# A change to a kernel

A Trainium2 kernel in Tile. Each change is traced through the code before it is run; then its result is given, and at the end why.

## The inputs

From the reference program:

~~~python
D_MODEL = 1024
BATCH = 1
SEQ = 256
DEPTH = 2
GRID_W = 64
CTX_LEN = 256
CONV_DIM = 256
CONV_GROUPS = 4
CONV_K = 3
POOL_DIM = 256
POOL_WINDOWS = (2, 4, 8, 16)
N_POOL = 4
POOL_GROUP_DIM = POOL_DIM // N_POOL
HEAD_DIM = 64
GQA_HEADS = 4
GQA_KV_HEADS = 2
GQA_DIM = GQA_HEADS * HEAD_DIM
GQA_SCALE = HEAD_DIM ** -0.5
MLA_HEADS = 4
MLA_NOPE_DIM = 64
MLA_ROPE_DIM = 32
MLA_QK_DIM = MLA_NOPE_DIM + MLA_ROPE_DIM
MLA_V_DIM = 64
MLA_Q_RANK = 256
MLA_KV_RANK = 128
MLA_DIM = MLA_HEADS * MLA_V_DIM
MLA_SCALE = MLA_QK_DIM ** -0.5
IN_LAYOUT = (("conv", 3 * CONV_DIM), ("pool", POOL_DIM), ("gqa_q", GQA_HEADS * HEAD_DIM),
             ("gqa_kv", 2 * GQA_KV_HEADS * HEAD_DIM), ("mla_q", MLA_Q_RANK), ("mla_kv", MLA_KV_RANK),
             ("mla_kr", MLA_ROPE_DIM))
D_IN = 3 * CONV_DIM + POOL_DIM + GQA_HEADS * HEAD_DIM + 2 * GQA_KV_HEADS * HEAD_DIM + MLA_Q_RANK + MLA_KV_RANK + MLA_ROPE_DIM
D_MIX = CONV_DIM + POOL_DIM + GQA_DIM + MLA_DIM
TOP_K = 2
~~~

The reference program's inputs, by name, type and shape:

~~~text
x: float32 [1, 256, 1024]
c: float32 [1, 1024]
ctx: float32 [1, 256, 1024]
c_ctx: float32 [1024]
w_mod: float32 [2, 1024, 6144]
b_mod: float32 [2, 6144]
norm1: float32 [2, 1024]
norm2: float32 [2, 1024]
w_in: float32 [2, 1024, 1952]
conv_w: float32 [2, 3, 256]
w_pool: float32 [2, 4, 64, 64]
pool_scale: float32 [2, 256]
gqa_q_norm: float32 [2, 64]
gqa_k_norm: float32 [2, 64]
mla_q_norm: float32 [2, 256]
mla_kv_norm: float32 [2, 128]
mla_w_uq: float32 [2, 256, 384]
mla_w_uk: float32 [2, 128, 256]
mla_w_uv: float32 [2, 128, 256]
mla_qk_q_norm: float32 [2, 96]
mla_qk_k_norm: float32 [2, 96]
w_out: float32 [2, 1024, 1024]
w_router: float32 [1024, 16]
b_router: float32 [16]
w_gate: float32 [2, 16, 1024, 1024]
w_up: float32 [2, 16, 1024, 1024]
w_down: float32 [2, 16, 1024, 1024]
~~~

## The kernel

This version passes the check below. Parts that the changes do not touch are left out, as marked.

~~~python
from contextlib import ExitStack
import numpy as np
import concourse.bass as bass
import concourse.tile as tile
from concourse import mybir
from concourse.bass import ds
from concourse._compat import with_exitstack
F32 = mybir.dt.float32
I32 = mybir.dt.int32
FR = mybir.dt.float32r
BF = mybir.dt.bfloat16
AF = mybir.ActivationFunctionType
ALU = mybir.AluOpType
AX = mybir.AxisListType
PSUM = bass.MemoryType.PSUM
ET = mybir.EngineType
D = 1024
EPS = 1e-6
GRID_W = 64
NE = 16
UNIT = 4096
NU = 11
BIG = 1e30
MAGIC = float(0x5F3759DF - 2 ** 31)
C_ID = 0
C_TRI = 128
C_IT = 256
C_GC, C_GS, C_MC, C_MS = 384, 448, 512, 544
C_RC = 576
C_E16 = 1088
C_E4 = 1104
C_II = 1108
C_AV = 1124
C_SW = 1132
C_PG = 1140
C_DT = 1144
C_W = 1400
def const_table():
    return np.stack([const_layer(0), const_layer(1)])
def const_layer(layer):
    c = np.zeros((128, C_W), np.float32)
    p = np.arange(128)
    c[:, C_ID:C_ID + 128] = np.eye(128, dtype=np.float32)
    c[:, C_TRI:C_TRI + 128] = (p[:, None] < p[None, :])
    c[:, C_IT:C_IT + 128] = -(p % (64 if layer else 32))[None, :]
    tok = np.arange(256)
    row = (tok // GRID_W).astype(np.float32)
    col = (tok % GRID_W).astype(np.float32)
    for rot, oc, os_ in ((64, C_GC, C_GS), (32, C_MC, C_MS)):
        n = rot // 4
        inv = np.power(np.float32(10000.0), -np.arange(n, dtype=np.float32) / np.float32(n)).astype(np.float32)
        ang = np.concatenate([row[:, None] * inv, col[:, None] * inv], axis=-1).astype(np.float32)
        for o, f in ((oc, np.cos), (os_, np.sin)):
            t = f(ang).astype(np.float32).reshape(2, 128, rot // 2)
            c[:, o:o + rot] = t.transpose(1, 0, 2).reshape(128, rot)
    t = np.arange(256)
    for ch in range(2):
        for half in range(2):
            w = (2, 4, 8, 16)[2 * ch + half]
            cnt = np.clip(t + w // 2, 0, 256) - np.clip(t - w // 2, 0, 256)
            c[64 * half:64 * half + 64, C_RC + 256 * ch:C_RC + 256 * ch + 256] = (1.0 / cnt)[None, :]
    c[:, C_E16:C_E16 + 16] = (16 - np.arange(16))[None, :]
    c[:, C_E4:C_E4 + 4] = (4 - np.arange(4))[None, :]
    c[:, C_II:C_II + 16] = (64 if layer else 32) * np.arange(16)[None, :]
    for i in range(4):
        for k in range(2):
            c[:, C_AV + 2 * i + k] = 128 * i + p + 1 if layer else 2 * (128 * i + p) + k + 1
    c[:, C_SW:C_SW + 6] = 1.0 / 64
    c[:, C_SW + 6] = 1.0 / 256
    c[:, C_SW + 7] = 1.0 / 128
    c[:, C_PG] = p // 32
    c[:, C_PG + 1] = p // 32 - 4
    if layer:
        c[:, C_DT:C_DT + 256] = 1 + np.arange(256)[None, :]
    else:
        c[:, C_DT:C_DT + 256] = 4096 + 128 * np.arange(256)[None, :] + (p - p // 32 + 4)[:, None]
    return c
ROLES = [
    dict(SM=0, PP=1, HT=2, HL=9, ZA=3, CV=4, CT=5, QQ=6, KK=7, A=(8, 4), B=(8, 10), O=(2, 10), BC=(4, 3),
         ring=[8, 9, 1, 7, 6, 4, 2, 10, 5, 3, 0]),
# ... lines 81 to 83 left out
DEPTH = 4
@with_exitstack
def dit_moe_kernel(ctx: ExitStack, tc, x, c, cctx_tok, c_ctx, w_mod, b_mod, norm1, norm2, w_in, conv_w, w_pool,
# ... lines 87 to 89 left out
    V, S, PE, G, SP = nc.vector, nc.scalar, nc.tensor, nc.gpsimd, nc.sync
    pool = ctx.enter_context(tc.tile_pool(name="main", bufs=1))
    dram = ctx.enter_context(tc.tile_pool(name="dram", bufs=1, space=bass.MemoryType.DRAM))
    psum = ctx.enter_context(tc.tile_pool(name="psum", bufs=1, space=PSUM))
    units = [pool.tile([128, UNIT], F32, name=f"u{i}", tag=f"u{i}") for i in range(NU)]
    x0 = pool.tile([128, 2, D], F32, name="x0")
    x1 = [pool.tile([128, D], F32, name=f"x{k + 2}", tag=f"x{k + 2}") for k in range(2)]
    gen = [0]
    def fresh(u, dt):
        gen[0] += 1
        units[u] = pool.tile([128, UNIT], dt, name=f"u{u}_{gen[0]}", tag=f"u{u}")
        return units[u]
    def fresh_x(k, dt):
        gen[0] += 1
        x1[k] = pool.tile([128, D], dt, name=f"x{k + 2}_{gen[0]}", tag=f"x{k + 2}")
        return x1[k]
    def X(i):
        return x0[:, i] if i < 2 else x1[i - 2]
    ident = pool.tile([128, 128], F32, name="ident")
    st = pool.tile([128, 64], F32, name="st")
    ab = pool.tile([128, 2, 2, 8], F32, name="ab")
    W = pool.tile([128, 3712], F32, name="W")
    wuq = W[:, 2688:3456].rearrange("p (k n) -> p k n", k=2)
    m_dram = dram.tile([2, 2, 6 * D], F32, name="m_dram")
    h2d = dram.tile([512 * 4, 256], F32, name="h2d")
    yd = dram.tile([4096 + 256 * 128, 256], F32, name="yd")
    hd = dram.tile([16 * 128, 256], F32, name="hd")
    def bank(tag="b", name="ps"):
        return psum.tile([128, 512], F32, name=name, tag=tag, bufs={"b": 2, "c": 2, "t": 2, "o": 1, "mod": 1}[tag])
    turn = [0]
    def bank2(name="ps"):
        turn[0] += 1
        return bank("bc"[turn[0] % 2], name=name)
    def bcast_row(src, n):
        return bass.AP(tensor=src.tensor, offset=src.offset, ap=[[0, 128], [1, n]])
    def rsqrt(y, v, hv, t):
        V.tensor_scalar(t.bitcast(I32), v.bitcast(I32), 1, None, op0=ALU.logical_shift_right)
        V.tensor_scalar(y.bitcast(I32), t.bitcast(I32), -1.0, MAGIC, op0=ALU.mult, op1=ALU.add)
        V.tensor_scalar(hv, v, 0.5, None, op0=ALU.mult)
        for _ in range(3):
            V.tensor_tensor(t, y, y, op=ALU.mult)
            V.tensor_tensor(t, t, hv, op=ALU.mult)
            V.scalar_tensor_tensor(y, t, 1.5, y, op0=ALU.subtract, op1=ALU.mult)
    def rsqrt1(y, v, hv, t):
        V.tensor_scalar(t.bitcast(I32), v.bitcast(I32), 1, None, op0=ALU.logical_shift_right)
        V.tensor_scalar(y.bitcast(I32), t.bitcast(I32), -1.0, MAGIC, op0=ALU.mult, op1=ALU.add)
        V.tensor_scalar(hv, v, 0.5, None, op0=ALU.mult)
        for _ in range(3):
            V.scalar_tensor_tensor(t, y, hv, y, op0=ALU.mult, op1=ALU.mult)
            V.scalar_tensor_tensor(y, t, 1.5, y, op0=ALU.subtract, op1=ALU.mult)
    def stats(i, n=1):
        return st[:, i:i + n]
    ctx.enter_context(tc.manual_schedule(engines={ET.SP}))
    big = []
    def big_load(dst, src):
        i = SP.dma_start(dst, src)
        if len(big) >= DEPTH:
            tc.add_manual_dep(i.ins, big[-DEPTH].ins.name,
                              mybir.DependencyInfo(mybir.DependencyClass.Sync, mybir.DependencyReason.DATA),
                              reason="bounded number of loads in flight")
        big.append(i)
    def cond(craw, sc):
        SP.dma_start(craw[:, 0], c.rearrange("o (p j) -> p (o j)", j=8))
        SP.dma_start(craw[:, 1], c_ctx.rearrange("(p j) -> p j", j=8))
        V.memset(sc, 0.0)
        for v in range(2):
            S.activation(sc[:, :, v], craw[:, v], AF.Silu)
        return sc
    def cond_at(a, b):
        return cond(W[:, a:a + 16].rearrange("p (v j) -> p v j", v=2), W[:, b:b + 256].rearrange("p (j m) -> p j m", j=8))
    sc0 = cond_at(3328, 3456)
    S.dma_start(ident, cst[0, :, C_ID:C_ID + 128])
    def mod_range(L, cc, stage, ureg, sc, after=None):
# ... lines 163 to 179 left out
        V.tensor_tensor(m, ps, m, op=ALU.add)
# ... lines 181 to 192 left out
    def mod_bc(dst, L, v, q):
        G.dma_start(dst, bcast_row(m_dram[L, v, 1024 * q:1024 * q + 1024], 1024))
    def layer_consts(L):
        R = ROLES[L]
        SM = units[R["SM"]]
        o = [C_W]
        def sm(n):
            a = SM[:, o[0]:o[0] + n]
            o[0] += n
            assert o[0] <= UNIT
            return a
        k = {}
        CS = k["CS"] = SM[:, 0:C_W]
# ... lines 206 to 240 left out
        CS, gg, gm, Cg, Sg, Cm, Sm = (K[n] for n in ("CS", "gg", "gm", "Cg", "Sg", "Cm", "Sm"))
# ... lines 242 to 257 left out
    def load_win(L, which, h):
        R = ROLES[L]
        wv = w_in[L].rearrange("(j p) n -> p j n", p=128)
        lo = (1024 if which == "A" else 0) + 512 * h
        n = min(512, 1952 - lo)
        t = units[R[which][h]][:, 0:8 * n].rearrange("p (j n) -> p j n", j=8)
        for q in range(2):
            big_load(t[:, 4 * q:4 * q + 4], wv[:, 4 * q:4 * q + 4, lo:lo + n])
        return t
    def attn_layer(L, K, win_a, mid, prefetch, combine):
        last = L == 1
        R = ROLES[L]
        strm = [0, 0, 1, 1]
        CS = K["CS"]
        nlat = 1 if last else 2
        NQ = 256 * nlat
# ... lines 274 to 277 left out
        XH = [W[:, 0:1024], W[:, 1024:2048]]
        order = [0, 1] if last else [1, 0]
        def split(h, l, src, eng):
            i = S.copy(h, src)
            eng.tensor_tensor(l, src, h.bitcast(F32), op=ALU.subtract)
            return i
        wring, slot = [], [0]
        def set_ring(ts):
            wring[:] = [t.rearrange("p (q n) -> p q n", q=2) for t in ts]
# ... lines 287 to 289 left out
        def follow(i, before):
            if before is not None:
                tc.add_manual_dep(i.ins, before.ins.name,
                                  mybir.DependencyInfo(mybir.DependencyClass.NoSync, mybir.DependencyReason.SCHED_ONLY),
                                  reason="the first stream goes ahead")
        def wslot(src):
            k = slot[0] % len(wring)
            slot[0] += 1
            n = int(np.prod(src.shape[1:]))
            h, l = (wring[k][:, q, 0:n] for q in range(2))
            if len(src.shape) == 3:
                h, l = (a_.rearrange("p (j n) -> p j n", j=src.shape[1]) for a_ in (h, l))
            i = split(h, l, src, V)
            if last and slot[0] <= 4:
                follow(i, combine.after)
            return h, l
# ... lines 306 to 333 left out
        if not last:
            set_ring([fresh_x(k, FR) for k in range(2)])
            early = [wslot(win_a[0][:, j, 0:512]) for j in range(2)]
            for j in range(8):
                for s in order:
                    o_ = raw[:, j, 256 * s:256 * s + 256]
                    A, B = ab[:, 1, s, j:j + 1], ab[:, 0, s, j:j + 1]
# ... lines 341 to 345 left out
        def mm3(ps, xh, xl, yh, yl, first, end):
            PE.matmul(ps, xh, yh, start=first, stop=False)
            PE.matmul(ps, xh, yl, start=False, stop=False)
            PE.matmul(ps, xl, yh, start=False, stop=end)
        if last:
            ZL = units[R["ZA"]][:, 0:2 * 928].rearrange("p (t n) -> p t n", t=2)
            ZC = units[R["ZA"]][:, 1856:1856 + 832].rearrange("p (t n) -> p t n", t=2)
        else:
            ZL = units[R["ZA"]][:, 0:4 * 928].rearrange("p (t n) -> p t n", t=4)
        def zp(s, a, b):
            if last and s == 1:
                lo = a - 256 if a < 512 else a - 512
                return ZC[:, 0:2, lo:lo + b - a]
            return ZL[:, 2 * s:2 * s + 2, a:b]
        def za(i, a, b):
            return zp(i // 2, a, b)[:, i % 2]
        QQ, KK = units[R["QQ"]], units[R["KK"]]
        QG = QQ[:, 0:2 * NQ].rearrange("p (k t) -> p k t", k=2)
        KG = QQ[:, 2 * NQ:2 * NQ + 512]
        QM = QQ[:, 2 * NQ + 512:6 * NQ + 512].rearrange("p (h t) -> p h t", h=4)
        if last:
            KM = QQ[:, 2048:4096].rearrange("p (h t) -> p h t", h=4)
            VM = units[R["ZA"]][:, 2688:3712].rearrange("p (t n) -> p t n", t=4)
        else:
            KM = KK[:, 0:2048].rearrange("p (h t) -> p h t", h=4)
            VM = KK[:, 2048:3072].rearrange("p (t n) -> p t n", t=4)
        PPu = units[R["PP"]]
        QKM = PPu[:, 0:1536].rearrange("p (t h d) -> p t h d", t=2, d=96)
        KM2 = PPu[:, 1536:3072].rearrange("p (t h d) -> p t h d", t=2, d=96)
        QN = PPu[:, 3072:3840].rearrange("p (t h d) -> p t h d", t=2, d=64)
        MT = W[:, 0:768].rearrange("p (k t c) -> p k t c", k=3, t=2)
        SQ = W[:, 768:1536].rearrange("p (t h d) -> p t h d", t=2, d=64)
# ... lines 378 to 380 left out
        def proj(tiles, seg, tags):
            kvonly = last and tiles[0] >= 2
            lo, hi = [(256, 512), (160, 416)][seg] if kvonly else [(0, 512), (0, 416)][seg]
            pss = [bank(t_) for t_ in tags]
            for j in range(8):
                wh, wl = early.pop(0) if early else wslot(win_a[seg][:, j, lo:hi])
                for i, ps in zip(tiles, pss):
                    ti = slice(128 * i, 128 * i + 128)
                    mm3(ps[:, 0:hi - lo], HTh[:, j, ti], HTl[:, j, ti], wh, wl, j == 0, j == 7)
            for i, ps in zip(tiles, pss):
                evac(i, seg, ps[:, 96:256] if kvonly and seg else ps)
# ... lines 392 to 532 left out
        TC = 256 * nlat
        ns = nlat
        CT = units[R["CT"]][:, 0:8 * TC].rearrange("p (k t) -> p k t", k=8)
        o = [8 * TC if last else 0]
        def cv(n):
            a = units[R["CV"]][:, o[0]:o[0] + n]
            o[0] += n
            return a
# ... lines 541 to 544 left out
        def sv(a):
            return a.rearrange("p (s t) -> p s t", s=ns)
# ... lines 547 to 549 left out
        def zt(ch):
            ps = bank("b")
            for jq in range(2):
                wh, wl = wslot(win_b[ch // 4][:, 4 * jq:4 * jq + 4, 128 * (ch % 4):128 * (ch % 4) + 128])
                for jj in range(4):
                    j = 4 * jq + jj
                    mm3(ps[:, 0:TC], wh[:, jj], wl[:, jj], HTh[:, j, 0:TC], HTl[:, j, 0:TC], j == 0, j == 7)
            return ps
        def v2(ps):
            return ps[:, 0:TC].rearrange("p (s t) -> p s t", s=ns)
# ... lines 560 to 595 left out
        for s0, nk in ([(0, 4)] if last else [(2, 2), (0, 4)]):
            NK = 128 * nk
            ksl = slice(128 * s0, 128 * s0 + NK)
            cq, ncq = pst[s0 // 2][:, 8], pst[s0 // 2][:, 9]
            for hp in range(4):
                po = bank("o", name="po")
                PTs = [PTb[(2 * hp + hh) % 4] for hh in range(2)]
                for hh in range(2):
                    h = 2 * hp + hh
                    pos = 2 * (h % 2) + h // 2 if h < 4 else h
                    for qt in range(2):
# ... lines 607 to 618 left out
                        P = Pb[n % 3][:, 0:NK]
# ... lines 620 to 643 left out
        if last:
            g1b, A2, B2 = [b0[:, 2048:3072]], [b0[:, 3072:4096]], [b1[:, C_W:C_W + 1024]]
        else:
            g1b, A2, B2 = ([b[:, 1024 * k:1024 * k + 1024] for b in (b1, b0)] for k in range(3))
# ... lines 648 to 658 left out
        lb = W[:, 3424:3456].rearrange("p (v e) -> p v e", e=16)
        plog = bank("mod", name="plog")
        for v in reversed(range(nv)):
            for c_ in range(2):
# ... lines 663 to 670 left out
        for n, i in enumerate(ts):
            if n == len(ts) - 1:
                hold = tc.manual_schedule(engines={ET.SP, ET.DVE})
                hold.__enter__()
            v = strm[i]
            h2 = H2[i % 2]
            for hh in range(2):
                ps = bank2()
                for k in range(8):
                    PE.matmul(ps, CT[:, k, 128 * i:128 * i + 128], wout[hh][:, k, :],
                              start=(k == 0), stop=(k == 7))
                if n == len(ts) - 1 and hh == 0:
                    prefetch(3)
                hs = slice(512 * hh, 512 * hh + 512)
# ... lines 685 to 699 left out
            def shift(before, i=i, h2=h2, rr=rr, v=v, n=n):
                V.scalar_tensor_tensor(h2, h2, rr, B2[v], op0=ALU.mult, op1=ALU.add)
                if not last:
                    S.dma_start(h2d[512 * i:512 * i + 512].rearrange("(p g) f -> p (g f)", g=4), h2)
            choose(n, lg[:, n], shift)
            if n == 1 and not last:
                prefetch(2)
        prefetch(4)
        r = finish(lambda: prefetch(5))
        hold.__exit__(None, None, None)
        return r
    def read_counts(cnt, most):
        return nc.values_load_multi_w_load_instructions(cnt[0:1, 0:NE + 1], min_val=0, max_val=most)[1]
    def router(L, K, ts, H2):
        NT = len(ts)
        SL = 64 if L else 32
        I = 128 * NT // SL
        I0 = 4
        CS = K["CS"]
        SM = units[ROLES[L]["SM"]]
        o = [2424 if L else C_W]
        def ru(*shape):
            n = int(np.prod(shape))
            a = SM[:, o[0]:o[0] + n]
            o[0] += n
            assert o[0] <= 3843
            if len(shape) == 1:
                return a
            nm = "abcd"[:len(shape)]
            return a.rearrange("p (%s) -> p %s" % (" ".join(nm), " ".join(nm)), **dict(zip(nm, shape)))
        tri, ones = ru(64).bitcast(BF), ru(64).bitcast(BF)
        ohb = ru(NT, 8).bitcast(BF)
        sums = ru(8).bitcast(BF)
        brh, s, sel, t16 = ru(16), ru(NT, 16), ru(NT, 16), ru(NT, 16)
        pr, gs, og, ms = ru(NT, 4, 6), ru(NT, 4), ru(NT, 4), ru(NT, 6)
        oh, ohv, pr2 = ru(2, NT, 16), ru(2, NT, 16), ru(2, NT, 16)
        pk, tt, nlo, hi = ru(2, NT), ru(2, NT), ru(2, NT), ru(2, NT)
        den, ohh = ru(NT), ru(NT, 2, I)
        e4, e16 = CS[:, C_E4:C_E4 + 4], CS[:, C_E16:C_E16 + 16]
        av = CS[:, C_AV:C_AV + 2 * 4].rearrange("p (t k) -> p k t", k=2)
        gwt = st[:, 32:32 + 2 * NT].rearrange("p (k t) -> p k t", k=2)
        if L:
# ... lines 742 to 744 left out
            OH = W[:, 3584:3616].rearrange("p (t e) -> p t e", e=16)
            pos1 = W[:, 3616:3648].rearrange("p (t e) -> p t e", e=16)
            keep = fresh_x(1, FR)
            iota1 = keep[:, 512:768]
            V.tensor_copy(iota1, CS[:, C_DT:C_DT + 256])
            XT = [W[:, 2048 + 512 * k:2560 + 512 * k].rearrange("p (i j t) -> p i j t", i=2, j=8) for k in range(2)]
            OHG = [keep[:, 768 + 128 * k:896 + 128 * k].rearrange("p (c s) -> p c s", c=2) for k in range(2)]
        else:
# ... lines 753 to 756 left out
            cf, key, cmax = ru(16), ru(16), ru(1)
        def select(e, pair, k):
            for c in range(2):
                V.tensor_scalar(OHG[k][:, c], iota1[:, 64 * pair:64 * pair + 64].bitcast(F32), pos1[:, c, e:e + 1],
                                OH[:, c, e:e + 1], op0=ALU.is_equal, op1=ALU.mult)
        def gather(k):
            pg = bank("mod", name="pg")
            for i in range(2):
                for c_ in range(2):
                    for g in range(4):
                        PE.matmul(pg[32 * g:32 * g + 32, 256 * i:256 * i + 256],
                                  OHG[k][:, c_, 32 * i:32 * i + 32].bitcast(F32), H2[c_][:, 256 * g:256 * g + 256],
                                  start=(c_ == 0), stop=(c_ == 1), tile_position=(0, 32 * g))
            return pg
        def spread(k, pg):
            for i in range(2):
                V.transpose(out=XT[k][:, i], in_=pg[:, 256 * i:256 * i + 256].rearrange("p (q j) -> p j q", j=8))
        MG = 1.5 * 2.0 ** 23 * SL
        V.memset(ones, 1.0)
        V.tensor_copy(tri, CS[:, C_TRI:C_TRI + 128])
        V.tensor_scalar(brh, K["br"], 0.5, None, op0=ALU.add)
        pb = bank("o", name="pb")[:, 0:128 if L else 64]
        cnt_i = st[:, 40:57].bitcast(I32)
        def first_max(src, wts, dst, tmp, n, k, op=ALU.is_equal):
            m, m2 = ms[:, n, 2 * k:2 * k + 1], ms[:, n, 2 * k + 1:2 * k + 2]
            V.tensor_reduce(m, src, axis=AX.X, op=ALU.max)
            V.scalar_tensor_tensor(tmp, src, m, wts, op0=ALU.is_equal, op1=ALU.mult)
            V.tensor_reduce(m2, tmp, axis=AX.X, op=ALU.max)
            V.tensor_scalar(dst, tmp, m2, None, op0=op)
        def choose(n, lg, shift):
# ... lines 787 to 801 left out
            for q, m in enumerate((tri, ones) if n == NT - 1 else (tri,)):
                if n:
                    PE.matmul(pp[:, 16 * q:16 * q + 16], ones, sums, start=True, stop=False)
                PE.matmul(pp[:, 16 * q:16 * q + 16], m, ohb[:, n], start=(n == 0), stop=True)
            if L:
                V.tensor_tensor(OH[:, n], oh[:, 0, n], oh[:, 1, n], op=ALU.add)
# ... lines 808 to 831 left out
            V.tensor_reduce(pk[:, :, n], pr2[:, :, n], axis=AX.X, op=ALU.add)
            V.tensor_scalar(tt[:, :, n], pk[:, :, n], 0.5 - SL // 2, MG, op0=ALU.add, op1=ALU.add)
            V.tensor_scalar(hi[:, :, n], tt[:, :, n], MG, None, op0=ALU.subtract)
            V.scalar_tensor_tensor(nlo[:, :, n], tt[:, :, n], MG, pk[:, :, n], op0=ALU.subtract, op1=ALU.subtract)
            V.tensor_tensor(ohh[:, n], CS[:, None, C_II:C_II + I].to_broadcast([128, 2, I]),
                            hi[:, :, n].unsqueeze(2).to_broadcast([128, 2, I]), op=ALU.is_equal)
            V.tensor_tensor(M1[n], CS[:, None, C_IT:C_IT + 128].to_broadcast([128, 2, 128]),
                            nlo[:, :, n].unsqueeze(2).to_broadcast([128, 2, 128]), op=ALU.is_equal)
            oi = ohh[:, n, :, 0:I0].unsqueeze(3).to_broadcast([128, 2, I0, 16])
            for w, src in enumerate((ohv, ohw) if L else (ohv,)):
                dst = M2[n][:, :, 64 * w:64 * w + 64]
                V.tensor_tensor(dst.rearrange("p k (i e) -> p k i e", e=16), oi,
                                src[:, :, n].unsqueeze(2).to_broadcast([128, 2, I0, 16]), op=ALU.mult)
            if L and n == NT - 1:
                spread(0, pg0)
            for k in range(2):
                PE.matmul(pb, M1[n][:, k], M2[n][:, k], start=(n == k == 0), stop=(n == NT - 1 and k == 1))
            if not L and n < NT - 1:
                gate_weights(n)
        def gate_weights(n):
            V.tensor_scalar(s[:, n], s[:, n], 0.5, 0.5, op0=ALU.mult, op1=ALU.add)
            V.tensor_tensor(pr2[:, :, n], oh[:, :, n], s[:, None, n].to_broadcast([128, 2, 16]), op=ALU.mult)
            V.tensor_reduce(gwt[:, :, n], pr2[:, :, n], axis=AX.X, op=ALU.add)
            V.tensor_tensor(den[:, n:n + 1], gwt[:, 0, n:n + 1], gwt[:, 1, n:n + 1], op=ALU.add)
            V.reciprocal(den[:, n:n + 1], den[:, n:n + 1])
            V.tensor_scalar(gwt[:, :, n], gwt[:, :, n], den[:, n:n + 1], None, op0=ALU.mult)
        def finish(full):
            if L:
                tvs = W[:, 3328:3456].rearrange("p (w n) -> p w n", w=2)
                V.tensor_copy(tvs, pb.rearrange("p (w n) -> p w n", w=2))
                full()
                return dict(read=lambda: read_counts(cnt_i, 256), tvs=tvs, keep=keep, XT=XT, select=select, gather=lambda k: spread(k, gather(k)))
            ig = W[:, 3328:3392].bitcast(I32)
            isx = W[:, 3392:3648].bitcast(I32)
            ti = tu[:, 2].bitcast(I32)
            def rows_in(dst, src, t):
                V.tensor_scalar(t, src, -1.0, 0.0, op0=ALU.add, op1=ALU.max)
                V.tensor_scalar(t, t, -2, None, op0=ALU.bitwise_and)
                V.tensor_scalar(dst, t, 2.0, CS[:, C_PG:C_PG + 1], op0=ALU.mult, op1=ALU.add)
            ig0 = W[:, 3664:3668].bitcast(I32)
            rows_in(ig0, pb[:, 0::16], ti[:, 0:4])
            V.tensor_copy(cnt_i[:, 16:17], cmax)
            pair = lambda a, b: a[:, None, :].to_broadcast([128, 16, 16]) if b else a.unsqueeze(2).to_broadcast([128, 16, 16])
            P, cmp = (W[:, a:a + 256].rearrange("p (q e) -> p q e", q=16) for a in (1536, 1792))
            rank, tot = W[:, 3668:3684], W[:, 3684:3700]
            eid = W[:, 3648:3664].bitcast(I32)
            V.tensor_tensor(cmp, pair(key, 1), pair(key, 0), op=ALU.is_gt)
            V.tensor_reduce(rank, cmp, axis=AX.X, op=ALU.add)
            V.tensor_scalar(rank, rank, float(SL), None, op0=ALU.mult)
            V.tensor_tensor(P, pair(CS[:, C_II:C_II + 16], 0), pair(rank, 1), op=ALU.is_equal)
            for src, dst, a, b in ((e16, eid, -1.0, 16.0), (cf, cnt_i[:, 0:16], 1.0, 0.0)):
                V.tensor_tensor(cmp, P, pair(src, 1), op=ALU.mult)
                V.tensor_reduce(tot, cmp, axis=AX.X, op=ALU.add)
                V.tensor_scalar(dst, tot, a, b, op0=ALU.mult, op1=ALU.add)
            order = nc.values_load_multi_w_load_instructions(
                eid[0:1, 0:16], engines=(ET.SP,), min_val=0, max_val=15,
                skip_runtime_bounds_check_because="a permutation of the experts")[1]
            pbs = tu[:, 1]
            for i in range(I0):
                V.tensor_tensor(cmp, P, pair(pb[:, 16 * i:16 * i + 16], 1), op=ALU.mult)
                V.tensor_reduce(pbs[:, 16 * i:16 * i + 16], cmp, axis=AX.X, op=ALU.add)
            rows_in(ig, pbs, ti)
            def rows(src, i0, i1, tv, tz):
                n = 16 * (i1 - i0)
                V.tensor_copy(tv, src)
                V.tensor_scalar(tz, tv, 0.0, None, op0=ALU.is_equal)
                V.tensor_tensor(tz, tz, CS[:, C_DT + 16 * i0:C_DT + 16 * i1], op=ALU.mult)
                V.tensor_scalar(tv, tv, 4.0, CS[:, C_PG + 1:C_PG + 2], op0=ALU.mult, op1=ALU.add)
                V.tensor_tensor(isx[:, 16 * i0:16 * i1], tv, tz, op=ALU.add)
            rows(pbs, 0, I0, tu[:, 0], tu[:, 2])
            gate_weights(NT - 1)
            pg = st[:, 24:25]
            V.tensor_copy(pg, CS[:, C_PG:C_PG + 1])
            most = nc.values_load_multi_w_load_instructions(cnt_i[0:1, NE:NE + 1], min_val=0, max_val=512)[1][0]
            with tc.If(most > 32 * I0):
                n = 16 * (I - I0)
                M2b = [W[:, a:a + 2 * n].rearrange("p (k i e) -> p k i e", k=2, e=16)
                       for a in (512, 2048, 2048 + 2 * n, 2048 + 4 * n)]
                for t in range(NT):
                    V.tensor_tensor(M2b[t], ohh[:, t, :, I0:I].unsqueeze(3).to_broadcast([128, 2, I - I0, 16]),
                                    ohv[:, :, t].unsqueeze(2).to_broadcast([128, 2, I - I0, 16]), op=ALU.mult)
                ps = bank("mod", name="ps")
                for t in range(NT):
                    for k in range(2):
                        PE.matmul(ps[:, 0:n], M1[t][:, k], M2b[t][:, k].rearrange("p i e -> p (i e)"),
                                  start=(t == k == 0), stop=(t == NT - 1 and k == 1))
                m1 = M1a.rearrange("p t k n -> p (t k n)")
                for i in range(I - I0):
                    V.tensor_tensor(cmp, P, pair(ps[:, 16 * i:16 * i + 16], 1), op=ALU.mult)
                    V.tensor_reduce(m1[:, 2 * n + 16 * i:2 * n + 16 * i + 16], cmp, axis=AX.X, op=ALU.add)
                rows(m1[:, 2 * n:3 * n], I0, I, m1[:, 0:n], m1[:, n:2 * n])
            read = lambda: nc.values_load_multi_w_load_instructions(cnt_i[0:1, 0:NE], min_val=0, max_val=512)[1]
            return dict(read=read, order=order, ig0=ig0, ig=ig, isx=isx, gwt=gwt, pg=pg, at={i: n for n, i in enumerate(ts)})
        return choose, finish
    class Ring:
        def __init__(self, L):
            self.L = L
            self.uo = ROLES[L]["ring"]
            self.W = {}
            self.n = 0
            self.order = None
        def to(self, n):
            while self.n < min(2 * n, 12 * NE):
                e, k = divmod(self.n, 12)
                nm, h = ("gu"[k % 2], k // 2) if k < 8 else ("d", k - 8)
                at = ds(self.order[e], 1) if self.order and e > 1 else slice(e, e + 1)
                src = dict(g=w_gate, u=w_up, d=w_down)[nm][self.L, at].rearrange("o (p j) n -> p (o j) n", j=8)[:, 2 * h:2 * h + 2, :]
                u, q = divmod(self.n % (2 * NU), 2)
                t = units[self.uo[u]].rearrange("p (q j n) -> p q j n", q=2, j=2)
                big_load(t[:, q], src)
                for jj in range(2):
                    self.W[e, nm, 2 * h + jj] = t[:, :, jj] if nm == "g" else t[:, q, jj]
                self.n += 1
    def keep_warm(tag, n):
        ps = bank(tag, name="warm")
        for _ in range(n):
            PE.matmul(ps[:, 0:128], ident, ident, start=True, stop=True)
    def gate_up(ring, e, xTs, pss, between=None, warm=None, lag=0):
        n = len(xTs)
        for _, k, j in sorted((j + lag * k, k, j) for k in range(n) for j in range(8)):
            if j == 6 and k == 0 and warm is not None:
                warm(6)
            w = ring.W[e, "g", j]
            for g in range(4):
                PE.matmul(pss[k][32 * g:32 * g + 32, :], xTs[k][:, j, :], w[:, :, 256 * g:256 * g + 256],
                          start=(j == 0), stop=(j == 7), tile_position=(0, 32 * g))
            if j == 3 and k == n - 1 and between is not None:
                between()
    def swiglu(ps, sg, hT):
        i = S.activation(sg, ps[:, 0:256], AF.Silu)
        V.tensor_tensor(sg, sg, ps[:, 256:512], op=ALU.mult)
        V.transpose(out=hT, in_=sg.rearrange("p (q j) -> p j q", j=8))
        return i
    def moe0(r, ring, tail, tables, late):
        order, ig0, ig, isx, gwt, pg, at = (r[n] for n in ("order", "ig0", "ig", "isx", "gwt", "pg", "at"))
        counts = []
        ring.order = order
        XG = [W[:, 256 * k:256 * k + 256] for k in range(4)]
        XT = [W[:, 1024 + 256 * k:1280 + 256 * k].rearrange("p (j t) -> p j t", j=8) for k in range(2)]
        HP = W[:, 1536:2048].rearrange("p (j t) -> p j t", j=8)
        HT = [HP[:, :, 0:32], HP[:, :, 32:64]]
# ... lines 973 to 975 left out
        SG = W[:, 3072:3328]
# ... lines 977 to 981 left out
        after = []
        def gather(src, ic, b):
            G.indirect_dma_start(out=XG[b], out_offset=None, in_=src,
                                 in_offset=bass.IndirectOffsetOnAxis(ap=ic, axis=0))
        def scatter(dst, ic, src):
            return G.indirect_dma_start(out=dst, out_offset=bass.IndirectOffsetOnAxis(ap=ic, axis=0), in_=src,
                                        in_offset=None)
        def tr(dst, src):
            V.transpose(out=dst, in_=src.rearrange("p (q j) -> p j q", j=8))
        def put(y, src, dst, ic):
            S.copy(y, src)
            G.memset(spacer, 0.0)
            i = scatter(dst, ic, y)
            for o_ in scat:
                tc.declare_no_dep(i.ins, o_.ins, reason="rows of other slots")
            scat.append(i)
        def down_x(e, hT, ic, tag, y=SG):
            pd = bank(tag, name="pd")
            for j in range(8):
                w = ring.W[e, "d", j]
                for g in range(4):
                    PE.matmul(pd[32 * g:32 * g + 32, 0:256], hT[:, j, :], w[:, 256 * g:256 * g + 256],
                              start=(j == 0), stop=(j == 7), tile_position=(0, 32 * g))
            put(y, pd[:, 0:256], yd, ic)
        def gi(i, e):
            return ig[:, 16 * i + e:16 * i + e + 1]
        def si(i, e):
            return isx[:, 16 * i + e:16 * i + e + 1]
        def rest_up(e):
            def body(it):
                V.tensor_scalar(it_[:, 1:2], it_[:, 0:1], 3, 2, op0=ALU.logical_shift_right, op1=ALU.logical_shift_left)
                V.tensor_scalar(it_[:, 2:3], it_[:, 1:2], 2044.0, pg, op0=ALU.min, op1=ALU.add)
                gather(h2d, it_[:, 2:3], 3)
                tr(XT[0], XG[3])
                ps = bank("o", name="psg")
                gate_up(ring, e, [XT[0]], [ps])
                S.activation(SG, ps[:, 0:256], AF.Silu)
                V.tensor_tensor(SG, SG, ps[:, 256:512], op=ALU.mult)
                G.dma_start(hd[ds(it * 128, 128), :], SG)
            return body
        def rest_down(e):
            def body(it):
                G.dma_start(SG, hd[ds(it * 128, 128), :])
                tr(XT[0], SG)
                down_x(e, XT[0], it_[:, 0:1], "o")
            return body
        def gu(e, ts, hs, tags):
            pss = [bank2("psg") if t_ is None else bank(t_, name="psg") for t_ in tags]
            gate_up(ring, e, [XT[t] for t in ts], pss, lag=2)
            for ps, h in zip(pss, hs):
                after[:] = [swiglu(ps, SGs[h], HT[h])]
        def fetch(e):
            for i in range(3):
                gather(h2d, gi(i, e) if e else ig0[:, i:i + 1], i)
        def spread():
            for i in range(3):
                tr(XT[i], XG[i])
        def dn(e, i, tag):
            down_x(e, HT[i], si(i, e), tag, Ys[i])
        def rest(e, f):
            with tc.For_i(4, (counts[e] + 31) // 32, 1) as it:
                V.tensor_copy(it_[:, 0:1], isx[:, ds(it * 16 + e, 1)])
                f(e)(it)
        fetch(0)
        spread()
        for e in range(NE):
            with tc.manual_schedule():
# ... lines 1049 to 1057 left out
                with tc.If(v > 64, **({"label": f"more{e}"} if e else {})) as cmp:
# ... lines 1059 to 1062 left out
                    with tc.If(v > 96, label=f"most{e}"):
                        tr(XT[0], XG[3])
                        gu(e, [0], [3], ["mod"])
                        with tc.If(v > 128):
                            rest(e, rest_up)
                            rest(e, rest_down)
                        dn(e, 3, "mod")
                    dn(e, 2, "o")
                with cmp.Else():
                    dn(e, 1, "t")
                if e + 1 < NE:
                    spread()
                else:
                    tables()
            ring.to(6 * e + 6 + NU)
            if e == NE - 2:
                tail()
        u7, u4, u1, u10 = (units[u] for u in (7, 4, 1, 10))
# ... lines 1081 to 1085 left out
        def loads(j):
            todo = {1: (0, 1, 2, 3), 3: (4,)}.get(j, ())
            for i in todo:
                if i == 4:
                    late()
                else:
                    SP.dma_start(Yt[i], yd[1024 * i:1024 * i + 1024].rearrange("(p k g) f -> p k (g f)", k=2, g=4))
        mod_range(1, 1, [units[0][:, 2048 * q:2048 * q + 2048] for q in range(2)], W[:, 2688:3200],
                  cond_at(2304, 2048), loads)
        def combine(i):
            t = tmp[i]
            S.activation(t, Yt[i][:, 0], AF.Copy, scale=gwt[:, 0, at[i]:at[i] + 1])
            V.scalar_tensor_tensor(t, Yt[i][:, 1], gwt[:, 1, at[i]:at[i] + 1], t, op0=ALU.mult, op1=ALU.add)
            V.tensor_tensor(t, t, g2b[i // 2], op=ALU.mult)
            V.tensor_tensor(X(i), X(i), t, op=ALU.add)
            return t
        combine.after = after[0]
        return combine
    def moe1(r, ring):
        tvs, keep, XT, select, gather = (r[n] for n in ("tvs", "keep", "XT", "select", "gather"))
        counts = []
        iota1 = keep[:, 512:768].bitcast(F32)
        OHT = [keep[:, 256 * k:256 * k + 256] for k in range(2)]
        yt = fresh_x(0, FR)
        Yh, Yl = yt[:, 0:512], yt[:, 512:1024]
        HT = [x0[:, 1, 512 * k:512 * k + 512].rearrange("p (j t) -> p j t", j=8) for k in range(2)]
        Yx = W[:, 2560:3072]
        SG = W[:, 3072:3328]
        g2b = x0[:, 0, 0:512]
        acc = [[bank2("acc") for h in range(2)] for c_ in range(2)]
        for c_ in range(2):
            for h in range(2):
                PE.matmul(acc[c_][h], ident, x0[:, c_, 512 * h:512 * h + 512], start=True, stop=False)
        for h in range(2):
            src = m_dram[1, 0, 5120 + 512 * h:5632 + 512 * h]
            SP.dma_start(g2b[64 * h:64 * h + 64], bass.AP(tensor=src.tensor, offset=src.offset, ap=[[0, 64], [1, 512]]))
        ring.to(NU)
        def gu(e, k, ts, between=None):
            pss = [bank("o" if k else "t", name="psg") for _ in ts]
            warm = (lambda n: keep_warm("mod", n)) if e + 1 == NE and not k and not ts[0] else None
            gate_up(ring, e, [XT[k][:, i] for i in ts], pss, between, warm)
            if warm is not None:
                warm(8)
            for ps, i in zip(pss, ts):
                swiglu(ps, SG, HT[k][:, :, 32 * i:32 * i + 32])
        def down(e, pair, k):
            c = slice(16 * pair + e, 16 * pair + e + 1)
            V.tensor_scalar(OHT[k], iota1, tvs[:, 0, c], None, op0=ALU.is_equal)
            pd = bank("o", name="pd")
            for j in range(8):
                w = ring.W[e, "d", j]
                for h in range(2):
                    PE.matmul(pd[64 * h:64 * h + 64, :], HT[k][:, j, :], w[:, 512 * h:512 * h + 512],
                              start=(j == 0), stop=(j == 7), tile_position=(0, 64 * h))
            V.scalar_tensor_tensor(Yx, pd, tvs[:, 1, c], g2b, op0=ALU.mult, op1=ALU.mult)
            if not k:
                S.copy(Yh, Yx)
                V.tensor_tensor(Yl, Yx, Yh.bitcast(F32), op=ALU.subtract)
        def combine(oht, ys, end=False):
            for y in ys:
                for c_ in range(2):
                    for h in range(2):
                        q = slice(64 * h, 64 * h + 64)
                        PE.matmul(acc[c_][h], oht[q, 128 * c_:128 * c_ + 128], y[q, :], start=False,
                                  stop=(end and y is ys[-1]))
        def more(v, pair, f, **label):
            with tc.If(v > 64 * pair, **label):
                f(pair)
                if pair < 3:
                    more(v, pair + 1, f)
        select(0, 1, 1)
        for e in range(NE):
            with tc.manual_schedule():
                def extra(pair):
                    if pair > 1:
                        select(e, pair, 1)
                    gather(1)
                    gu(e, 1, [0])
                    with tc.If(v > 64 * pair + 32):
                        gu(e, 1, [1])
                    down(e, pair, 1)
                    combine(OHT[1].bitcast(F32), [Yx])
                V.memset(HT[0][:, :, 32:64], 0.0)
                if e:
                    tc.mark_branch_hint_location(f"half{e}", counts[e] > 32, engines=[ET.PE])
                gu(e, 0, [0], (lambda: combine(OHT[0], [Yh, Yl])) if e else None)
                if not e:
                    counts.extend(r["read"]())
                v = counts[e]
                with tc.If(v > 32, **({"label": f"half{e}"} if e else {})):
                    tc.mark_branch_hint_location(f"pair{e}", v > 64, engines=[ET.PE])
                    gu(e, 0, [1])
                    more(v, 1, extra, label=f"pair{e}")
                if e + 1 < NE:
                    select(e + 1, 0, 0)
                    select(e + 1, 1, 1)
                    gather(0)
                down(e, 0, 0)
                if e + 1 == NE:
                    keep_warm("mod", 6)
                    combine(OHT[0], [Yh, Yl], True)
            ring.to(6 * e + 6 + NU)
        fu = units[ROLES[1]["ring"][0]]
        for c_ in range(2):
            for h in range(2):
                t = fu[:, 1024 * c_ + 512 * h:1024 * c_ + 512 * h + 512]
                (V.tensor_copy if h else S.copy)(t, acc[c_][h])
                S.dma_start(out[0, 128 * c_:128 * c_ + 128, 512 * h:512 * h + 512], t)
    MB = units[7][:, 3072:4096]
    def load_x(i):
        src = x[0, 128 * i:128 * i + 128, :] if i < 2 else cctx_tok[0, 128 * i - 256:128 * i - 128, :]
        SP.dma_start(X(i), src)
    def halves(*us):
        return [units[u][:, 2048 * q:2048 * q + 2048] for u in us for q in range(2)]
    V.memset(MB, 0.0)
    for i in (2, 3, 0, 1):
# ... lines 1202 to 1208 left out
    def mid0():
        st0[1] = load_win(0, "B", 1)
        mod_range(0, 1, halves(5), MB, sc0)
    def mid0b():
        st0[0] = load_win(0, "B", 0)
        mod_range(0, 2, halves(5), MB, sc0)
    def mid1():
        stage = [x0.rearrange("p a n -> p (a n)"), halves(5)[1]]
        for cc in (0, 2):
            mod_range(1, cc, stage, MB, sc0)
        return [st0[0], st0[1]]
    def load_out(L):
        R = ROLES[L]
        wo = []
        for h in range(2):
            t = units[R["O"][h]].rearrange("p (k n) -> p k n", k=8)
            big_load(t, w_out[L].rearrange("(k p) n -> p k n", p=128)[:, :, 512 * h:512 * h + 512])
            wo.append(t)
        return wo
    def mid2():
        wo = load_out(0)
        for i in (2, 3, 0, 1):
            load_x(i)
        return wo
    r0 = attn_layer(0, K0, A0, (mid0, mid0b, mid1, mid2), lambda n: ring0.to((2, 5, 6, 7, 10)[n]), lambda i: units[1][:, 0:1024])
    ring0.to(NU)
    st1 = {}
    def tail0():
        st1["K"] = layer_consts(1)
        st1["A"] = [load_win(1, "A", 0)]
    comb = moe0(r0, ring0, tail0, lambda: layer_tables(st1["K"]),
                lambda: st1["A"].append(load_win(1, "A", 1)))
    st1[1] = load_win(1, "B", 1)
    ring1 = Ring(1)
    def late_b():
        st1[0] = load_win(1, "B", 0)
    r1 = attn_layer(1, st1["K"], st1["A"], (lambda: None, late_b, lambda: [st1[0], st1[1]], lambda: load_out(1)),
                         lambda n: ring1.to((4, 7, 7, 8, 10, NU)[n]), comb)
    moe1(r1, ring1)
_INS = ['x', 'c', 'ctx', 'c_ctx', 'w_mod', 'b_mod', 'norm1', 'norm2', 'w_in', 'conv_w', 'w_pool', 'pool_scale',
        'gqa_q_norm', 'gqa_k_norm', 'mla_q_norm', 'mla_kv_norm', 'mla_w_uq', 'mla_w_uk', 'mla_w_uv',
        'mla_qk_q_norm', 'mla_qk_k_norm', 'w_out', 'w_router', 'b_router', 'w_gate', 'w_up', 'w_down']
_OUTS = [((1, 256, 1024), 'float32')]
def kernel(**inputs):
# ... lines 1253 to 1259 left out
    for name in _INS + ['cst']:
        a = const_table() if name == 'cst' else _np.ascontiguousarray(inputs[name])
        arrays[f"in_{name}_dram"] = a
        args.append(nc.dram_tensor(f"in_{name}_dram", a.shape, _mybir.dt.from_np(a.dtype), kind="ExternalInput").ap())
    for i, (shape, dtype) in enumerate(_OUTS):
        dt = _mybir.dt.from_np(_np.dtype(dtype))
        args.append(nc.dram_tensor(f"out_{i}_dram", shape, dt, kind="ExternalOutput").ap())
# ... lines 1267 to 1272 left out
~~~

## The check

Each version is built for the chip and then run in the instruction-level simulator with its race detector on. The run must end, and the outputs must be finite and agree with the reference within bounds. A version can fail by a data race, a semaphore race, a deadlock, NaN or inf, wrong values, a read of memory that it has not written, or a refusal by the build. The simulator fills memory that was never written with NaN and refuses most reads of bytes that still belong to an earlier tile. Tile gives a tile its slot at its first write; tiles of one tag take their slots in the order in which the code first writes them, while other ready work may be reordered; a deadlock over slots is found when the kernel is built. The race detector takes semaphore waits and drains, with what follows from them, as order. Queue order serves between TensorE's matmuls and transposes, except in the row-tile case below; on another engine it does not order a compute instruction's write after an earlier compute instruction's read, whatever the distance. It also counts as data races, when nothing orders them, two engines on one PSUM bank and 32-partition quadrant, reads included; two matmuls from different row tiles of one tiling mode into one bank and quadrant; and two Pool instructions in which different Q7 cores both read or both write the same 16 partitions, the cores being counted from each operand's start partition. A wait on an engine's compute instruction covers its earlier compute instructions. Most reads of SBUF or PSUM bytes last written under another tensor's name are refused, padding included.

## Change 1, to the kernel above

~~~diff
--- before.py
+++ after.py
@@ -34,7 +34,8 @@
 C_SW = 1132
 C_PG = 1140
 C_DT = 1144
-C_W = 1400
+C_RK = 1400
+C_W = 1416
 def const_table():
     return np.stack([const_layer(0), const_layer(1)])
 def const_layer(layer):
@@ -62,6 +63,8 @@
     c[:, C_E16:C_E16 + 16] = (16 - np.arange(16))[None, :]
     c[:, C_E4:C_E4 + 4] = (4 - np.arange(4))[None, :]
     c[:, C_II:C_II + 16] = (64 if layer else 32) * np.arange(16)[None, :]
+    q = np.arange(16)
+    c[:, C_RK:C_RK + 16] = np.where(q < 2, q, np.where(q % 2 == 0, 1 + q // 2, 17 - q // 2))[None, :]
     for i in range(4):
         for k in range(2):
             c[:, C_AV + 2 * i + k] = 128 * i + p + 1 if layer else 2 * (128 * i + p) + k + 1
@@ -877,8 +880,7 @@
             eid = W[:, 3648:3664].bitcast(I32)
             V.tensor_tensor(cmp, pair(key, 1), pair(key, 0), op=ALU.is_gt)
             V.tensor_reduce(rank, cmp, axis=AX.X, op=ALU.add)
-            V.tensor_scalar(rank, rank, float(SL), None, op0=ALU.mult)
-            V.tensor_tensor(P, pair(CS[:, C_II:C_II + 16], 0), pair(rank, 1), op=ALU.is_equal)
+            V.tensor_tensor(P, pair(CS[:, C_RK:C_RK + 16], 0), pair(rank, 1), op=ALU.is_equal)
             for src, dst, a, b in ((e16, eid, -1.0, 16.0), (cf, cnt_i[:, 0:16], 1.0, 0.0)):
                 V.tensor_tensor(cmp, P, pair(src, 1), op=ALU.mult)
                 V.tensor_reduce(tot, cmp, axis=AX.X, op=ALU.add)
@@ -1138,7 +1140,7 @@
                     PE.matmul(pd[64 * h:64 * h + 64, :], HT[k][:, j, :], w[:, 512 * h:512 * h + 512],
                               start=(j == 0), stop=(j == 7), tile_position=(0, 64 * h))
             V.scalar_tensor_tensor(Yx, pd, tvs[:, 1, c], g2b, op0=ALU.mult, op1=ALU.mult)
-            if not k:
+            if not k and e + 1 < NE:
                 S.copy(Yh, Yx)
                 V.tensor_tensor(Yl, Yx, Yh.bitcast(F32), op=ALU.subtract)
         def combine(oht, ys, end=False):
@@ -1167,23 +1169,26 @@
                     combine(OHT[1].bitcast(F32), [Yx])
                 V.memset(HT[0][:, :, 32:64], 0.0)
                 if e:
-                    tc.mark_branch_hint_location(f"half{e}", counts[e] > 32, engines=[ET.PE])
-                gu(e, 0, [0], (lambda: combine(OHT[0], [Yh, Yl])) if e else None)
+                    tc.mark_branch_hint_location(f"half{e}", counts[e] > (64 if e + 1 == NE else 32), engines=[ET.PE])
+                gu(e, 0, [0, 1] if e + 1 == NE else [0], (lambda: combine(OHT[0], [Yh, Yl])) if e else None)
                 if not e:
                     counts.extend(r["read"]())
                 v = counts[e]
-                with tc.If(v > 32, **({"label": f"half{e}"} if e else {})):
-                    tc.mark_branch_hint_location(f"pair{e}", v > 64, engines=[ET.PE])
-                    gu(e, 0, [1])
-                    more(v, 1, extra, label=f"pair{e}")
+                if e + 1 == NE:
+                    more(v, 1, extra, label=f"half{e}")
+                else:
+                    with tc.If(v > 32, **({"label": f"half{e}"} if e else {})):
+                        tc.mark_branch_hint_location(f"pair{e}", v > 64, engines=[ET.PE])
+                        gu(e, 0, [1])
+                        more(v, 1, extra, label=f"pair{e}")
                 if e + 1 < NE:
                     select(e + 1, 0, 0)
                     select(e + 1, 1, 1)
                     gather(0)
                 down(e, 0, 0)
                 if e + 1 == NE:
-                    keep_warm("mod", 6)
-                    combine(OHT[0], [Yh, Yl], True)
+                    keep_warm("mod", 2)
+                    combine(OHT[0].bitcast(F32), [Yx], True)
             ring.to(6 * e + 6 + NU)
         fu = units[ROLES[1]["ring"][0]]
         for c_ in range(2):
~~~

### Trace

1. Diff, hunk by hunk.
   - `C_RK = 1400`, `C_W = 1416`: the constant table, SM's head, the start of `sm()`, the layer-0 start of `ru()`, and `B2`'s slice `b1[:, C_W:C_W + 1024]` all move by 16 columns.
   - `const_layer`: 16 new columns of ranks, indexed by slot q.
   - `finish` (layer 0): `rank` is no longer scaled by SL, and `P` compares `C_RK` with it.
   - moe1 `down`: the Yh/Yl split is skipped for e = 15.
   - moe1 loop: for e = 15 both halves run at once (`[0, 1]`), using PSUM tag "t"; the If on 32 is removed.
   - moe1 tail: `keep_warm("mod", 2)`, and the last combine takes `OHT[0].bitcast(F32)` with `[Yx]`.

2. C_W growth. `sm()` asserts `o[0] <= UNIT` and layer 0's `ru()` asserts `o[0] <= 3843`. The printed layer-0 `ru` calls (NT 4, I 16) sum as follows: tri and ones 128, ohb 32, sums 8, brh 16, s/sel/t16 192, pr 96, gs/og/ms 56, oh/ohv/pr2 384, pk..hi 32, den 4, ohh 128, cf/key/cmax 33, giving 1109. From 1416 that ends at 2525. The allocations of lines 753 to 756 and of layer_consts are left out, so neither total can be formed; the build's assertion stays an open risk and not a finding.

3. The literal 2424. The layer-1 router starts with `o = [2424 if L else C_W]`, and the old `C_W + 1024` was exactly 2424. `B2` is now `b1[:, 1416:2440]`. If b1 is layer 1's SM unit, columns 2424 to 2439 belong both to `B2` and to `tri`, which is `ru(64)` at 2424:2488. The role table for layer 1 is left out, but an offset of C_W inside b1 makes sense only behind the constants of SM. Whichever of the two is written last spoils the other: the mask's first 32 bf16 columns, or the shift of features 1008 to 1023. That would be finite wrong values most likely, in layer 1. A strong suspicion, resting on an unseen dict line; it also comes late in the run.

4. The new rank table, by hand. `np.where(q < 2, q, np.where(q % 2 == 0, 1 + q // 2, 17 - q // 2))`.
   - q = 0, 1: 0, 1.
   - Even q = 2, 4, 6, 8, 10, 12, 14: 2, 3, 4, 5, 6, 7, 8.
   - Odd q = 3, 5, 7, 9, 11, 13, 15: 16, 15, 14, 13, 12, 11, 10.
   
   The set is 0 to 8 and 10 to 16. Value 9 is missing and 16 is present. Is rank perhaps counted from 1 or able to reach 16?

5. Range of rank. `V.tensor_tensor(cmp, pair(key, 1), pair(key, 0), op=ALU.is_gt)` puts key[b] > key[a] at [a, b], and the reduce over the last axis gives, for each expert a, the number of keys larger than its own. An expert is not larger than itself, so rank lies in 0 to 15. The old code agrees: `C_II` held 32q for q = 0 to 15 and rank was multiplied by 32, so slot q matched rank q. For a permutation every rank 0 to 15 occurs once. Rank 16 therefore occurs never, and rank 9 is matched by no slot.

6. What slot 3 gets. P[3, :] is all zero. For `(e16, eid, -1.0, 16.0)`, tot[3] = 0, so eid[3] = 16, outside the declared `max_val=15`; the runtime check is skipped by `skip_runtime_bounds_check_because`. For `(cf, cnt_i, 1.0, 0.0)`, counts[3] = 0. `Ring.to` at expert 3 uses `ds(self.order[e], 1)` with 16: `w_gate[0, 16]` is, by address, layer 1's expert 0, still inside the two-layer tensor, so data arrive, though from the wrong expert. Whether the simulator refuses an index past its dimension is not shown; the address itself is in the allocation.

7. What slot 3 does with zeros. `pbs` entries for q = 3 are 0, so `rows_in` gives max(-1, 0) = 0 and gathers valid h2d rows. In `rows`, `tz = (tv == 0) * C_DT`, and C_DT is 4096 + 128n + (p - p // 32 + 4), so with the `C_PG + 1` term (p // 32 - 4) the destination is at least 4096: dump rows. Slot 3 writes no token row.

8. Consequence for the rank-9 expert. Its tokens' (token, k) rows lie in yd rows 0 to 4095 (512 tokens x 2 choices x 4 row groups = 4096). Each is scattered only by the slot that holds that expert's positions, and no slot does. With 1024 choices over 16 experts the mean is 64, so the tenth expert in the ordering has tokens in any ordinary input.

9. Who else writes those rows? The printed writers of yd are `put` through `scatter(dst, ic, y)` from `down_x`, always with si/isx indices. The overflow branch (`most > 32 * I0`) uses the same `P`, so it too omits rank 9. No printed memset or DMA fills yd; parts of moe0 are left out, but nothing printed initialises it.

10. Who reads them? `SP.dma_start(Yt[i], yd[1024 * i:1024 * i + 1024]...)` loads all 4096 rows. `combine` then computes `S.activation(t, Yt[i][:, 0], AF.Copy, scale=gwt...)` and adds `Yt[i][:, 1]` times its gate. Rows never written hold the simulator's NaN fill; NaN times a gate is NaN, and `V.tensor_tensor(X(i), X(i), t, op=ALU.add)` puts it into the residual stream. From there it reaches norms, attention and the output. This happens in layer 0's combine, before step 3's layer-1 collision has effect. Certain on every schedule.

11. Remaining moe1 edits. For e = 15, `gu(e, 0, [0, 1])` takes two "t" banks of the two that exist; `warm` uses "mod". `XT[0][:, 1]` was written by `spread(0, gather(0))` for both i at e = 14. `swiglu` writes both 32-column halves of HT[0] after the memset. Nothing missing there.

12. Last combine. `Yx` is [128, 512], written by `down` itself on V from all 128 PSUM partitions; for e = 15 no later `extra` intervenes, because `more` comes before `down(e, 0, 0)`. `OHT[0]` as F32 has the same bytes, and `extra` already pairs that cast with Yx. Legal fp32 operands; the skipped Yh/Yl have no reader afterwards. Closed.

13. Weighing. The missing rank 9 is arithmetic on printed lines and leaves token rows of yd unwritten, which reach the stream as NaN. The 2424 collision would give wrong values later. An allocation assertion in unseen lines, or a refusal of index 16 or of the unwritten DRAM read itself, are the alternatives. Forecast: NaN appears in layer 0's combine.

Verdict before the run: it produces NaN or inf (chance of passing: 3 in 100).

### Result

The version produced NaN or inf.

~~~text
NonfiniteError: yd_83 has 20480 nan elements, 7.8125%
~~~

## Trying a fix

Steps 4 and 8 to 10 found it: `yd_83`'s 20480 NaN elements are 80 rows of 256, 7.8125% of a 1024-row load, hence 20 unwritten choices. Odd slots need `16 - q // 2`. Step 3's stale `2424` likely overlaps `B2`, so it must follow `C_W`.

~~~diff
--- before.py
+++ after.py
@@ -65,5 +65,5 @@
     c[:, C_II:C_II + 16] = (64 if layer else 32) * np.arange(16)[None, :]
     q = np.arange(16)
-    c[:, C_RK:C_RK + 16] = np.where(q < 2, q, np.where(q % 2 == 0, 1 + q // 2, 17 - q // 2))[None, :]
+    c[:, C_RK:C_RK + 16] = np.where(q < 2, q, np.where(q % 2 == 0, 1 + q // 2, 16 - q // 2))[None, :]
     for i in range(4):
         for k in range(2):
@@ -721,5 +721,5 @@
         CS = K["CS"]
         SM = units[ROLES[L]["SM"]]
-        o = [2424 if L else C_W]
+        o = [C_W + 1024 if L else C_W]
         def ru(*shape):
             n = int(np.prod(shape))
~~~

Odd slots 3 to 15 now hold 15 down to 9, so every rank has one slot and every choice's yd rows are scattered. Layer 1's router starts at 2440, where `B2` ends; its printed allocations total 566 columns and stop near 3006, well under 3843. The risk left is a literal offset in left-out lines that assumes the old 1400, or a layer-1 fault hidden behind the NaN. Both look less likely than a pass. Chance of passing: 85 in 100.

The patched version passed the check.

The run confirms that a complete rank table cures the NaN; the patched version was not run on a chip. It adds no ordering and gives up no part of the change. The `C_W + 1024` hunk rests on left-out roles for `B2`, and since no run tested it alone, the overlap is not proven. The forecast's risk of a left-out literal did not show in this run.

## Why change 1 failed

The deciding rule is the code's own arithmetic: a slot table in a one-hot match must be a permutation of the ranks that it is compared with. A rank without a slot drops its expert from `P`, and so from every table made from `P`. Before the change, `C_II` held 32q and `rank` was multiplied by 32, so each of the ranks 0 to 15 met its own slot.

On a chip the rows would hold whatever DRAM held before and one expert's output would be lost, so the result is harmed there too; not run.

The trace in hindsight. Steps 4 and 5 decided it, and steps 8 to 10 followed the loss to `yd`. One place is off, in two steps: step 13's "NaN appears in layer 0's combine", and step 10's path from that combine into the residual stream; the message names `yd`, so the NaN was likely caught at the load that precedes the combine, which step 13 named only as an alternative. The result settles step 6's doubt about index 16: the run got as far as `yd`.

Step 3's second fault rested on the unseen layer-1 roles. In the patched version the router's area starts at 2440, where `B2`, ending before 2440, does not meet it. The NaN came earlier, so no run shows the overlap's effect. Step 2's unseen totals fitted, since the build went through. Step 5 assumes distinct keys, whose making is left out.

To carry over. When a lookup table replaces a regular sequence in a one-hot match, write out all its entries and check that they are a permutation of the values they are compared with. When a size constant grows, look for literals that were derived from it, such as an offset equal to the old sum.
